# A change to a kernel

A Trainium2 kernel in raw Bass. Each change is traced through the code before it is run; then its result is given, and at the end why.

## The inputs

From the reference program:

~~~python
D_MODEL = 2048
BATCH = 1
SEQ = 128
DEPTH = 2
DEC_BATCH = 1
DEC_SEQ = 128
PAST_LEN = 128
GRID_W = 64
HEAD_DIM = 128
H_A = 6
H_B = 6
KV_B = 2
REP_B = H_B // KV_B
G_C = 4
C_GROUP = 128
W_A = H_A * HEAD_DIM
W_B = H_B * HEAD_DIM
W_C = G_C * C_GROUP
MIX_WIDTH = W_A + W_B + W_C
NA_ROWS = 8
NA_COLS = 16
WIN = 128
BLK = 128
CHUNK = 128
D_FF = -(-8 * D_MODEL // (3 * 256)) * 256
N_MOD = 6
ROPE_BASE = 10000.0
NORM_EPS = 1e-6
ATTN_SCALE = HEAD_DIM ** -0.5
Q_A = 0
K_A = Q_A + W_A
V_A = K_A + W_A
Q_B = V_A + W_A
K_B = Q_B + W_B
V_B = K_B + KV_B * HEAD_DIM
U_C = V_B + KV_B * HEAD_DIM
V_C = U_C + W_C
IN_WIDTH = V_C + W_C
kernel_name = 'hybrid_prefix_diffusion_step'
_drawn_inputs = setup_inputs
def setup_inputs(seed: int = 0) -> dict:
    key = jax.random.key(seed)
    ks = jax.random.split(key, 26)
    def nrm(k, shape, s):
        return jax.random.normal(k, shape, jnp.float32) * s
    D = D_MODEL
    return {
        'x_prompt': nrm(ks[0], (BATCH, SEQ, D), 1.0),
        'x_sample': nrm(ks[1], (DEC_BATCH, DEC_SEQ, D), 1.0),
        'cache_a_k': nrm(ks[2], (DEC_BATCH, DEPTH, H_A, PAST_LEN, HEAD_DIM), 1.0),
        'cache_a_v': nrm(ks[3], (DEC_BATCH, DEPTH, H_A, PAST_LEN, HEAD_DIM), 1.0),
        'cache_b_k': nrm(ks[4], (DEC_BATCH, DEPTH, KV_B, PAST_LEN, HEAD_DIM), 1.0),
        'cache_b_v': nrm(ks[5], (DEC_BATCH, DEPTH, KV_B, PAST_LEN, HEAD_DIM), 1.0),
        'c': nrm(ks[6], (DEC_BATCH, D), 1.0),
        'c_ctx': nrm(ks[7], (D,), 1.0),
        'mod_w': nrm(ks[8], (DEPTH, D, N_MOD * D), 0.5 * D ** -0.5),
        'mod_b': nrm(ks[9], (DEPTH, N_MOD * D), 0.02),
        'norm_mix_pre': 1.0 + nrm(ks[10], (DEPTH, D), 0.05),
        'norm_mix_post': 1.0 + nrm(ks[11], (DEPTH, D), 0.05),
        'norm_ffn_pre': 1.0 + nrm(ks[12], (DEPTH, D), 0.05),
        'norm_ffn_post': 1.0 + nrm(ks[13], (DEPTH, D), 0.05),
        'w_in': nrm(ks[14], (DEPTH, D, IN_WIDTH), D ** -0.5),
        'w_out': nrm(ks[15], (DEPTH, MIX_WIDTH, D), MIX_WIDTH ** -0.5),
        'rpb_a': nrm(ks[16], (DEPTH, H_A, 2 * NA_ROWS - 1, 2 * NA_COLS - 1), 0.3),
        'sink_b': nrm(ks[17], (DEPTH, KV_B, REP_B), 1.0),
        'gmlp_ln_g': 1.0 + nrm(ks[18], (DEPTH, W_C), 0.05),
        'gmlp_ln_b': nrm(ks[19], (DEPTH, W_C), 0.02),
        'gmlp_w': nrm(ks[20], (DEPTH, G_C, CHUNK, CHUNK), CHUNK ** -0.5),
        'gmlp_b': 1.0 + nrm(ks[21], (DEPTH, G_C, CHUNK), 0.1),
        'w_gate': nrm(ks[22], (DEPTH, D, D_FF), D ** -0.5),
        'w_up': nrm(ks[23], (DEPTH, D, D_FF), D ** -0.5),
        'w_down': nrm(ks[24], (DEPTH, D_FF, D), D_FF ** -0.5),
    }
def setup_inputs(seed=0):
    import zlib
    import numpy as np
    out = dict(_drawn_inputs(seed))
    spreads = {}
    factors = {'norm_mix_post': 2.707,
     'norm_ffn_post': 2.92,
     'rpb_a': 5.05,
     'sink_b': 8.0,
     'gmlp_ln_g': 4.256,
     'gmlp_ln_b': 8.0,
     'cache_b_k': 2.89}
    for name, (base, spread) in spreads.items():
        noise = np.random.default_rng([zlib.crc32(name.encode()), seed]).standard_normal(out[name].shape)
        drawn = base * np.exp(spread * noise) if base else spread * noise
        out[name] = __import__('jax').numpy.asarray(drawn.astype(out[name].dtype))
    for name, factor in factors.items():
        out[name] = (out[name] * factor).astype(out[name].dtype)
    return out
~~~

## The kernel

This version passes the check below. Parts that the changes do not touch are left out, as marked.

~~~python
from contextlib import ExitStack
import numpy as np
import concourse.bass as bass
from concourse import mybir
F32 = mybir.dt.float32
F32R = mybir.dt.float32r
ALU = mybir.AluOpType
ACT = mybir.ActivationFunctionType
AX_X = mybir.AxisListType.X
P = 128
D = 2048
KD = D // P
DEPTH = 2
CH = 512
ND = D // CH
NH = 6
KVB = 2
GC = 4
W_IN = 4608
W_INC = W_IN // CH
Q_A, K_A, V_A, Q_B, K_B, V_B, U_C, V_C = 0, 768, 1536, 2304, 3072, 3328, 3584, 4096
FF = 5632
FFC = FF // CH
# ... lines 24 to 28 left out
GRID = 64
KB = 2
UNIT = KD // KB
RING = 4
LEAD = 4
IN_ONE = {1: range(0, 4), 5: range(4, 8)}
IN_FIRST, IN_SECOND = {3: range(0, 4)}, {3: range(4, 8)}
LOAD_ONE = {0: [0], 1: [1], 2: [2], 3: [3], 4: [4], 5: [5], 6: [6], 7: [7]}
LOAD_FIRST, LOAD_SECOND = ({0: [j], 2: [j + 1], 4: [j + 2], 6: [j + 3]} for j in (0, 4))
MOD_INIT = 2 * ND
MOD_WIN = W_INC // 2
MOD_OUT = ND // 2
APART = 4
def turn_order(l, which):
    if l == which == 0:
        return [(s, b) for b in range(ND) for s in range(2)]
    return [(0, 0), (0, 1), (1, 0), (1, 1), (0, 2), (1, 2), (0, 3), (1, 3)]
TURN_AT = {((0,), 5): (2, 3), ((1,), 1): (4,), ((1,), 3): (5,), ((1,), 6): (6,), ((0, 1), 8): (7,)}
def scaled_by_act(l, which, i):
    return i % 2 == 1 if l == which == 0 else i in (0, 2, 5, 7)
def edge_of(l, which):
    return 2 * l + which
OUT_MODS = {3: (0, range(0, 4)), 8: (0, range(4, 8)), 13: (1, range(0, 4)), 19: (1, range(4, 8)), 24: (2, range(0, 4))}
OUT_FETCH = {4: (0, (0, 1)), 5: (0, (2, 3)), 11: (0, (4, 5)), 12: (0, (6, 7)), 16: (1, (0, 1)), 17: (1, (2, 3)),
             22: (1, (4, 5)), 23: (1, (6, 7)), 27: (2, (0, 1)), 28: (2, (2, 3)), 31: (2, (4, 5, 6, 7))}
MOD_PE = [2, 3, 4, 8, 9, 10]
MOD_DVE = [5, 6, 7, 11]
MPIECES = 2 * KD
FFN_PIECE = [104, 472]
DVE_FIRST = {5: FFN_PIECE[0] + 8, 6: FFN_PIECE[0] + 92, 7: FFN_PIECE[0] + 176, 11: FFN_PIECE[1] + 8}
def dve_piece_at(v, i):
    return DVE_FIRST[v] + 5 * i // 2
def dve_reduce_at(v):
    return dve_piece_at(v, MPIECES - 1)
DVE_PIECES = {dve_piece_at(v, i): (v, i) for v in MOD_DVE for i in range(MPIECES)}
MOD_FETCH = {g - 3: e for g, e in DVE_PIECES.items()}
MOD_REDUCE = {dve_reduce_at(v): v for v in MOD_DVE}
MOD_TAIL = {dve_reduce_at(v) + 2: v for v in MOD_DVE}
MOD_ROW = {dve_reduce_at(v) + 5: v for v in MOD_DVE}
MOD_COLS = {dve_reduce_at(v) + 8: v for v in MOD_DVE}
def dve_op(v, i, s=0):
    return (MOD_DVE.index(v) * MPIECES + i) * 2 + s
def ring_piece(m=None, j=0, v=None, i=0):
    if v is None:
        return m * UNIT + j + MPIECES * sum(d < vector_of(m) for d in MOD_DVE)
    return MOD_INIT * UNIT + MPIECES * (v - 2) + i
def vector_of(m):
    return 0 if m < MOD_INIT else MOD_PE[(m - MOD_INIT) // ND]
GELU_BEFORE = [("turn_ck", 1), ("turn", 1, 1)]
BANKS = ["A0", "A1", "B0", "B1", "M", "X0", "X1", "T"]
def attention_steps():
    def mods(*parts):
        return [(f"mod_{p}",) for p in parts]
    s = mods("first") + [("turn", 0, b) for b in range(5)] + mods("second")
    s += [("score", 0), ("gate",), ("turn_ws",), ("turn_ck", 0), ("turn_ck", 1)] + mods("tail", "first")
    s += [("score", 1)] + [("turn", 1, b) for b in range(3)] + [("soft", 0)] + mods("second")
    s += [("norm_v", 0), ("turn", 1, 3), ("turn", 1, 4), ("value", 0), ("soft", 1)] + mods("tail", "first")
    s += [("score", 2), ("norm_v", 1)] + mods("second") + [("value", 1)] + mods("tail", "first")
    s += [("score", 3), ("soft", 2), ("gate_c", 0), ("gate_c", 1)] + mods("second")
    s += [("value", 2), ("soft", 3), ("turn_c", 0), ("turn_c", 1)] + mods("tail", "first")
    s += [("value", 3)] + mods("second", "tail")
# ... lines 90 to 96 left out
QUARTER = 2 * W_INC
# ... lines 98 to 105 left out
START_FETCH = {g + 3 + h: (m, js[2 * h:2 * h + 2]) for g, (m, js) in START_MOD.items() for h in range(2)}
# ... lines 107 to 110 left out
class Plan:
    def __init__(self):
        self.unit, self.mod, self.use = 0, 0, dict.fromkeys(BANKS, 0)
        self.fills, self.fill = dict.fromkeys(BANKS, 0), {}
        self.at = {}
        self.turn_bank = 0
        self.acc_bank = 0
        self.mark(("init",))
        self.take("X0")
        self.mods(MOD_INIT)
        for l in range(DEPTH):
            self.pre(l, 0)
            self.mark((l, "win"))
            self.unit += W_INC
            self.mods(MOD_WIN)
            self.takes(["A0", "A1"], (W_INC + 1) // 2 if l else ND * W_INC // 2)
            self.takes(["B0", "B1"], W_INC // 2 if l else ND * W_INC // 2)
            self.mark((l, "att"))
            self.attention(l)
            self.mark((l, "out"))
            self.unit += ND
            self.takes(["A0", "A1", "B0", "B1"], ND // 2)
            self.mods(MOD_OUT + 1)
            self.pre(l, 1)
            for g, (_, n) in enumerate(GROUPS):
                self.mark((l, "up", g))
                self.unit += 2 * n
                self.takes(["A0", "A1", "B0", "B1", "X0", "X1"], n)
# ... lines 139 to 142 left out
                self.takes(["A0", "A1", "B0", "B1"], ND // 2)
    def mark(self, key):
        self.at[key] = (self.unit, self.mod, dict(self.use))
    def mods(self, n):
        self.mod += n
        self.takes(["M", "T"], n)
    def takes(self, banks, n):
        for b in banks:
            self.use[b] += n
            if b in ("X0", "X1", "T"):
                self.fills[b] += n
    def take(self, bank):
        self.use[bank] += 1
        self.fills[bank] += 1
        self.fill[(bank, self.use[bank] - 1)] = self.fills[bank]
        return bank, self.use[bank] - 1
    def turn(self):
        self.turn_bank ^= 1
        return self.take(("X0", "X1")[self.turn_bank])
# ... lines 162 to 164 left out
    def pre(self, l, which):
        self.mark((l, "pre", which))
        self.at[(l, "pre_uses", which)] = [self.take(f"X{i % 2}") for i in range(2 * ND)]
    def gate(self, l, which):
        self.at[(l, "gate_use", which)] = self.take("X1")
    def attention(self, l):
        uses = []
        for step in attention_steps():
# ... lines 173 to 176 left out
            elif step[0] == "score":
                banks = [self.acc() for _ in score_banks(step[1])]
            elif step[0] == "value":
                banks = [self.turn() for _ in range(2 if step[1] < 2 else 3)] + [self.acc() for _ in range(2)]
# ... lines 181 to 184 left out
            elif step[0] == "mod_first":
                self.mods(1)
            uses.append((step, banks, mine if step[0] == "mod_first" else mine - 1))
        self.at[(l, "attention")] = uses
def build_program(nc, a):
    plan = Plan()
    TOTAL = plan.unit * UNIT
# ... lines 192 to 195 left out
    with ExitStack() as ctx:
        def sem(name):
            return ctx.enter_context(nc.semaphore(name))
        def sb(name, shape, dt=F32, at=ctx):
            return at.enter_context(nc.sbuf_tensor(name, shape, dt))
        bank = {b: ctx.enter_context(nc.psum_tensor(f"bank_{b}", [P, CH], F32)) for b in BANKS}
# ... lines 202 to 207 left out
        xt_hi = sb("xt_hi", [P, KD, 2 * P], F32R)
        with ExitStack() as until_mix:
            gate_ffn = sb("gate_ffn", [P, 2, D], F32, until_mix)
        xt_lo = sb("xt_lo", [P, KD, 2 * P], F32R)
# ... lines 212 to 232 left out
        ident = sb("ident", [P, P])
# ... lines 234 to 269 left out
        PADW = 2 * GRID - 1
# ... lines 271 to 274 left out
        freed = {b: sem(f"freed_{b}") for b in BANKS}
# ... lines 276 to 300 left out
        sq_ready = sem("sq_ready")
        ms_ready = sem("ms_ready")
        rstd_ready = sem("rstd_ready")
# ... lines 304 to 336 left out
        def z_complete(engine, l):
            for b in ("A0", "A1", "B0", "B1"):
                engine.wait_ge(freed[b], plan.at[(l, "att")][2][b] + 1)
        def sq_count(l, which):
            return 8 + 16 * edge_of(l, which)
        def last_edge(l, which):
            return edge_of(l, which) == 2 * DEPTH - 1
# ... lines 344 to 349 left out
        def _(sp):
            def mod_room(q):
# ... lines 352 to 354 left out
                for v in MOD_DVE:
                    i = q - ring_piece(v=v)
                    if 0 <= i < MPIECES:
                        return sp.wait_ge(acc_step, dve_op(v, i, 1) + 1)
                sp.wait_ge(mod_used, q - MPIECES * sum(ring_piece(v=v) <= q for v in MOD_DVE) + 1)
# ... lines 360 to 374 left out
            def mod_chunk(m, l, js=range(UNIT), col=None):
                for j in js:
# ... lines 377 to 385 left out
            def both(u, w, col, m=0, l=0, behind={}, js=range(UNIT)):
                for j in js:
                    piece(u, j, w[j * KB * P:(j + 1) * KB * P, bass.ds(col, CH)])
                    if j in behind:
                        mod_chunk(m, l, behind[j])
            def first_unit(u, w, col):
                both(u, w, col, js=range(LEAD))
            def both_rest(u, w, col, m, l):
                for j in range(LEAD):
                    mod_chunk(m, l, LOAD_FIRST.get(j, []))
                both(u, w, col, m, l, LOAD_FIRST, range(LEAD, UNIT))
            def start_load(q):
                _, c, j = start_piece(q)
                piece(0, q, a["w_in"][0, j * KB * P:(j + 1) * KB * P, c * CH:(c + 1) * CH])
            for m in range(2):
                mod_chunk(m, 0, range(0, 4), start_chunk(m))
                if m == 0:
                    for q in range(LEAD):
                        start_load(q)
                mod_chunk(m, 0, range(4, 8), start_chunk(m))
            for q in range(LEAD, ND * QUARTER):
                start_load(q)
                if q in START_FETCH:
                    m, js = START_FETCH[q]
                    mod_chunk(m, 0, js, start_chunk(m))
            for q in range(ND * QUARTER, ND * QUARTER + LEAD + 1):
                if q in START_FETCH:
                    m, js = START_FETCH[q]
                    mod_chunk(m, 0, js)
            for l in range(DEPTH):
                if l:
                    u, m, _ = plan.at[(l, "win")]
                    w = a["w_in"][l]
                    both_rest(u, w, 0, m, l)
                    both(u + 1, w, CH, m, l, LOAD_SECOND)
                    for i in range(1, W_INC // 2):
                        both(i * 2 + u, w, i * 2 * CH, i + m, l, LOAD_FIRST)
                        both(i * 2 + (u + 1), w, i * 2 * CH + CH, i + m, l, LOAD_SECOND)
                    both(u + W_INC - 1, w, (W_INC - 1) * CH)
                u, m, _ = plan.at[(l, "out")]
                w = a["w_out"][l]
                first_unit(u, w, 0)
                for step, _, m_att in plan.at[(l, "attention")]:
                    if step[0] == "mod_first":
                        mod_chunk(m_att, l)
                for q in range(LEAD, ND * UNIT):
                    i, j = divmod(q, UNIT)
                    both(u + i, w, i * CH, js=[j])
                    if q in OUT_FETCH:
                        mi, js = OUT_FETCH[q]
                        mod_chunk(m + mi, l, js)
                first_unit(plan.at[(l, "up", 0)][0], a["w_gate"][l], 0)
                for g, (c0, n) in enumerate(GROUPS):
                    u, _, _ = plan.at[(l, "up", g)]
                    both(u, a["w_gate"][l], c0 * CH, js=range(0 if g else LEAD, UNIT))
# ... lines 441 to 444 left out
                    u, m, _ = plan.at[(l, "down", g)]
# ... lines 446 to 451 left out
                if l + 1 < DEPTH:
                    first_unit(plan.at[(l + 1, "win")][0], a["w_in"][l + 1], 0)
# ... lines 454 to 461 left out
        def _(pool):
# ... lines 463 to 477 left out
            load(ident[:], a["c_ident"], const_loaded)
# ... lines 479 to 493 left out
            def gate_store(l, which):
                i = 2 * l + which
                bk, n = plan.at[(l, "gate_use", which)]
# ... lines 497 to 503 left out
            def edge_powers(l, which):
                k = 1 + 4 * edge_of(l, which)
                if last_edge(l, which):
                    for s in range(2):
                        power(ms[:, s:s + 1], rstd[:, s:s + 1], ms_ready, k + s + 1, rstd_ready)
                    return
                for s in (0, 0, 1, 1):
                    k += 1
                    power(ms[:, s:s + 1], rstd[:, s:s + 1], ms_ready, k, rstd_ready)
            power(ms[:], rstd[:], ms_ready, 1, rstd_ready)
            for l in range(DEPTH):
                pool.wait_ge(xt_ready, xt_count(l, 0))
                pool.wait_ge(w_used, (plan.at[(l, "win")][0] + 4) * UNIT)
# ... lines 517 to 524 left out
                for qr in range(2):
                    for kr in range(2):
                        first = (l * NH * 3 + kr - qr + 1) * PADW + GRID - 1
                        src = bass.AP(rpb_rows.tensor, first,
# ... lines 529 to 552 left out
                for step, banks, _ in plan.at[(l, "attention")]:
                    if step in (("value", 0), ("value", 1)):
                        for b, i in banks[-2:]:
                            pool.wait_ge(filled[b], plan.fill[(b, i)])
                    elif step == ("turn_c", 0):
                        pool.wait_ge(filled[banks[0][0]], plan.fill[banks[0]])
# ... lines 559 to 561 left out
                pool.wait_ge(w_used, plan.at[(l, "down", 2)][0] * UNIT)
# ... lines 563 to 565 left out
        def _(pe):
# ... lines 567 to 570 left out
            def dense(u, pair, i, hi, lo, nk=KD, ph=0, ready=None, m=None, behind={}, first=0, last=0):
                free(pair + "0", i)
                free(pair + "1", i)
                n = nk // KB
                for js in (range(first), range(first, n - last), range(n - last, n)):
                    together = js.start == first and js.stop == n - last
                    for streams in [(0, 1)] if together else [(0,), (1,)]:
                        for j in js:
                            if streams[0] == 0:
                                pe.wait_ge(lo_ready, u * UNIT + (ph + j + 1))
                            slot = (ph + j) % RING
                            for kb in range(KB):
                                k = j * KB + kb
                                if ready:
                                    ready(k, streams)
                                mm = products(pair, k, hi, lo, slot, kb, nk, streams=streams)
                            if streams[-1] == 0:
                                if j == n - 1:
                                    mm.then_inc(half_done, 1)
                                continue
                            mm.then_inc(w_used, 1)
                            if j in behind:
                                mod(m, behind[j])
                            dve_vector(u * UNIT + ph + j)
            def dve_vector(g):
                if g in MOD_REDUCE:
                    v = MOD_REDUCE[g]
                    pe.wait_ge(acc_step, dve_op(v, MPIECES))
# ... lines 599 to 605 left out
            def products(pair, k, hi, lo, slot, kb, nk=KD, first=0, last=None, streams=(0, 1)):
                for s in streams:
                    t = slice(s * P, (s + 1) * P)
                    for n, (xs, ws_) in enumerate([(lo, whi), (hi, wlo), (hi, whi)]):
                        mm = pe.matmul(bank[f"{pair}{s}"][:], xs[:, k, t], ws_[:, slot, kb, :],
                                       start=(k == first and n == 0),
                                       stop=(k == (nk - 1 if last is None else last) and n == 2))
                return mm
            def start():
                for m in range(2):
                    mod(m)
                    mod_tail(m)
                turn_x(0, 0, 0)
                turn_x(0, 0, 1)
                use = plan.at[(0, "win")][2]
                for q in range(ND * QUARTER):
                    n, c, j = start_piece(q)
                    r = q % QUARTER
                    e = W_INC * n + c
                    pair = "AB"[e % 2]
                    if r % 2 == 0:
                        for s in range(2):
                            free(f"{pair}{s}", use[f"{pair}{s}"] + e // 2)
# ... lines 629 to 631 left out
                    for kb in range(KB):
                        mm = products(pair, j * KB + kb, xt_hi, xt_lo, q % RING, kb, first=4 * n, last=4 * n + 3)
# ... lines 634 to 636 left out
                    if n + 1 < ND and r == 6:
                        mod_tail(2 * n + 2)
                    if n + 1 < ND and r == 12:
                        mod_tail(2 * n + 3)
                        turn_x(0, 0, 2 * n + 2)
                        turn_x(0, 0, 2 * n + 3)
                mod_tail(MOD_INIT + ND - 1)
            def mod(m, js=range(UNIT)):
                if m >= MOD_INIT:
                    return mod_quarter(m, js)
                for j in js:
# ... lines 648 to 654 left out
            def mod_quarter(m, js):
                for j in js[::2]:
# ... lines 657 to 664 left out
            def mod_tail(m):
                if not mod_ends(m):
                    return
                if m == MOD_INIT + ND - 1:
                    pe.wait_ge(rsel4_ready, 1)
                    pe.wait_ge(ones_ready, 1)
                vector_turn(mod_tail_of(m), rsel if m < MOD_INIT else rsel4)
            def vector_turn(i, sel):
                pe.wait_ge(mrow_ready, i + 1)
                free("T", i)
                w = sel.shape[-1]
                for t in range(4):
                    mm = pe.matmul(bank["T"][:, w * t:w * t + w], mrow[:, t * P:(t + 1) * P], sel[:],
                                   start=True, stop=True)
                mm.then_inc(filled["T"], 1)
            def turn(b, i, tiles):
                free(b, i)
                for n, t in enumerate(tiles):
                    mm = pe.transpose(bank[b][:, n * P:(n + 1) * P], t, ident[:])
                mm.then_inc(filled[b], 1)
            def turn_x(l, which, i):
                s, b = turn_order(l, which)[i]
                pe.wait_ge(xn_ready, 8 * edge_of(l, which) + i + 1)
                turn(*plan.at[(l, "pre_uses", which)][i], [f[:, s, (4 * b + t) * P:(4 * b + t + 1) * P] for t in range(4)])
            def pre(l, which):
                done = xt_count(l, which) - 8
                def ready(k, streams):
                    if (streams, k) in TURN_AT:
                        for i in TURN_AT[(streams, k)]:
                            turn_x(l, which, i)
                    if k % 4 == 0:
                        pe.wait_ge(xt_ready, done + {(0,): 1 + k // 4, (1,): 3 + k // 4, (0, 1): 2 + k // 2}[streams])
                turn_x(l, which, 0)
                turn_x(l, which, 1)
                return ready
            def gates(l, which):
                pe.wait_ge(gate_ready, 2 * l + which + 1)
                bk, i = plan.at[(l, "gate_use", which)]
                free(bk, i)
                pe.matmul(bank[bk][0:2 * KD, 0:P], gatev[:].rearrange("p s k -> p (s k)"), ident[:],
                          start=True, stop=True).then_inc(filled[bk], 1)
            def attention(l):
                got = {}
                for step, banks, m in plan.at[(l, "attention")]:
                    kind = step[0]
                    if kind in ("mod_first", "mod_second"):
                        mod(m, range(UNIT // 2) if kind == "mod_first" else range(UNIT // 2, UNIT))
                    elif kind == "mod_tail":
                        mod_tail(m)
# ... lines 714 to 778 left out
                        read(*got[("gate_c", s)][0])
                        turn(*banks[0], [z[:, s, U_C + g * P:U_C + (g + 1) * P] for g in range(GC)])
                    if banks:
                        got[step] = banks
                return got
            pe.wait_ge(const_loaded, 16 * N_CONST)
            pe.wait_ge(freed["X0"], 1)
            for t in range(4):
                mm = pe.transpose(bank["X0"][:, t * P:(t + 1) * P], vrows[:, t, :], ident[:])
            mm.then_inc(filled["X0"], 1)
            pe.wait_ge(cond_ready, 1)
            start()
            for l in range(DEPTH):
                u, m, use = plan.at[(l, "win")]
                def pair(i, ready=None):
                    dense(i * 2 + u, "A", i + use["A0"], xt_hi, xt_lo, ready=ready, m=i + m, behind=IN_FIRST,
                          first=APART if ready else 0)
                    dense(i * 2 + (u + 1), "B", i + use["B0"], xt_hi, xt_lo, m=i + m, behind=IN_SECOND)
                    mod_tail(i + m)
                if l:
                    pair(0, pre(l, 0))
                    for i in range(1, W_INC // 2):
                        pair(i)
                    dense(u + W_INC - 1, "A", use["A0"] + W_INC // 2, xt_hi, xt_lo)
                got = attention(l)
                u, m, use = plan.at[(l, "out")]
                for step, banks in got.items():
                    if step[0] in ("value", "turn_c"):
                        for b, i in banks[-2:]:
                            read(b, i)
                for i in range(ND):
                    at = {q % UNIT: mj for q, mj in OUT_MODS.items() if q // UNIT == i}
                    def burst(k, streams):
                        if k % KB == 0 and k // KB - 1 in at:
                            mi, js = at[k // KB - 1]
                            mod(m + mi, js)
                    dense(i + u, "AB"[i % 2], i // 2 + use["AB"[i % 2] + "0"], xt_hi, xt_lo, ready=burst,
                          last=APART if i == ND - 1 else 0)
                mod(m + MOD_OUT, range(UNIT // 2, UNIT))
                mod_tail(m + MOD_OUT)
                ready = pre(l, 1)
                for g, (c0, n) in enumerate(GROUPS):
                    u, _, use = plan.at[(l, "up", g)]
                    def turn_hidden(i):
                        for s in range(2):
                            read(f"B{s}", i + use[f"B{s}"])
                            turn(f"X{s}", i + use[f"X{s}"], [hid[:, s, t * P:(t + 1) * P] for t in range(4)])
                    dense(u, "A", use["A0"], xt_hi, xt_lo, ready=None if g else ready, first=0 if g else APART)
                    for i in range(0, n - 1):
                        dense(i * 2 + (u + 1), "B", i + use["B0"], xt_hi, xt_lo)
                        dense(i * 2 + (u + 2), "A", i + (use["A0"] + 1), xt_hi, xt_lo)
                        turn_hidden(i)
                    dense(u + 2 * n - 1, "B", use["B0"] + n - 1, xt_hi, xt_lo)
# ... lines 832 to 837 left out
                    def hidden_ready(k, streams):
                        if k % 4 == 0:
                            for s in range(2):
                                read(f"X{s}", use[f"X{s}"] + k // 4)
                    u, _, use2 = plan.at[(l, "down", g)]
                    for i in range(ND):
                        p = "AB"[i % 2]
                        dense(u, p, use2[p + "0"] + i // 2, ht_hi, ht_lo, nk=4 * n, ph=2 * n * i,
                              ready=hidden_ready if i else hidden_first,
                              last=APART if g == len(GROUPS) - 1 and i == ND - 1 else 0)
        def ahead(split, u, ph=0, pieces=UNIT, between=None, leave=0, late=None):
            for j in range(pieces - leave):
                split(u, ph + LEAD + j)
                if late:
                    late(j)
                if between and j == pieces - 1 - max(leave, 1):
                    between()
# ... lines 855 to 857 left out
        def _(act):
            n_sq = [0]
            n_hi = [0]
            def split(u, ph):
# ... lines 862 to 867 left out
                if u * UNIT + ph in MOD_ROW:
                    v = MOD_ROW[u * UNIT + ph]
                    act.wait_ge(acc_read, MOD_DVE.index(v) + 1)
                    row(vector_tail(v))
            def fill_of(b, i):
                act.wait_ge(filled[b], plan.fill.get((b, i), i + 1) if isinstance(i, int) else i + 1)
            def square(src, dst):
                if n_sq[0]:
                    act.wait_ge(sq_ready, n_sq[0])
                n_sq[0] += 1
                act.activation(junk[:], src, ACT.Square, accum_out=dst).then_inc(sq_ready, 1)
# ... lines 879 to 881 left out
            def mod_row(i):
                if not mod_ends(i):
                    return
                act.wait_ge(mod_used, i * UNIT + UNIT)
                row(mod_tail_of(i))
            def row(i):
                if i:
                    act.wait_ge(filled["T"], i)
                act.copy(mrow[:], bank["M"][:]).then_inc(mrow_ready, 1)
            def pre_scale(l, which, i):
# ... lines 892 to 895 left out
                bk, n = plan.at[(l, "pre_uses", which)][i]
                fill_of(bk, n)
                if b > 1:
                    act.wait_ge(xt_ready, xt_count(l, which) - 8 + order.index((s, b - 2)) + 1)
# ... lines 900 to 904 left out
            def pre_high(l, which, i):
                s, b = turn_order(l, which)[i]
                bk, n = plan.at[(l, "pre_uses", which)][i]
                act.wait_ge(freed[bk], n + 2)
                high(xt_hi[:, 4 * b:4 * b + 4, s * P:(s + 1) * P], xtmp[:, b % 2, s])
# ... lines 910 to 915 left out
            def turnover(l, which, u, ph, pieces, use, split, m=None):
                def x_squares(s):
                    for n in range(ND):
                        act.wait_ge(x_new, 8 * edge_of(l, which) + ND * s + n + 1)
                        square(x[:, s, n * CH:(n + 1) * CH], ssx[:, s, n:n + 1])
                n = ND - 1
                if which == 0:
                    act.wait_ge(half_done, edge_of(l, which) + 1)
                    act.copy(f[:, 0, n * CH:D], bank["B0"][:]).then_inc(freed["B0"], 1)
                act.wait_ge(freed["B0"], use["B0"] + 3)
                f_square(0, n)
                if last_edge(l, which):
                    act.wait_ge(freed["B1"], use["B1"] + 3)
# ... lines 929 to 932 left out
                act.wait_ge(freed["B1"], use["B1"] + 3)
                f_square(1, n)
                if m:
                    mod_row(m)
# ... lines 937 to 950 left out
            def start():
                for m in range(2):
                    mod_row(m)
                act.wait_ge(vec_ready, 1)
                pre_pair(0, 0, 0)
                for q in range(ND * QUARTER):
                    n, r = divmod(q, QUARTER)
                    split(0, q + LEAD)
                    if n + 1 < ND and r in (5, 11):
                        mod_row(2 * n + 2 + (r == 11))
# ... lines 961 to 963 left out
                mod_row(MOD_INIT + ND - 1)
            def attention(l):
                z_complete(act, l)
                for step, banks, m in plan.at[(l, "attention")]:
                    kind = step[0]
                    if step in GELU_BEFORE:
                        s = GELU_BEFORE.index(step)
                        act.activation(z[:, s, U_C:W_IN], z[:, s, U_C:W_IN], ACT.Gelu_apprx_tanh).then_inc(gelu_ready, 1)
                    if kind == "mod_second":
                        mod_row(m)
                    elif kind in ("turn", "turn_ck", "turn_ws"):
# ... lines 975 to 977 left out
                        if b == "X0":
# ... lines 979 to 996 left out
                    elif kind == "value":
                        n = step[1]
                        s, ty = divmod(n, 2)
                        for j, (b, i) in enumerate(banks[:-2]):
                            if b == "X0":
# ... lines 1002 to 1004 left out
                        for (b, i), heads in zip(banks[-2:], (range(0, 4), range(4, 6))):
# ... lines 1006 to 1008 left out
                            high(xt_hi[:, k0:k0 + k, s * P:(s + 1) * P], four(bank[b][:])[:, 0:k, :])
                    elif kind == "turn_c":
# ... lines 1011 to 1013 left out
                        high(xt_hi[:, 12:16, s * P:(s + 1) * P], four(bank[b][:]))
            def exp_last(n):
                act.activation(esink[:, n, 0:1], nmax[:, n, 0:1], ACT.Copy).then_inc(exp_ready, 1)
            act.wait_ge(freed["X0"], 2)
            act.activation(silu_c[:].rearrange("p c t -> p (c t)"), vcols[:, 3 * P:3 * P + 2 * KD],
                           ACT.Silu).then_inc(silu_ready, 1)
            for j in range(LEAD):
                split(0, j)
            act.wait_ge(x_loaded, 32)
            for n in range(ND):
                for s in range(2):
                    square(x[:, s, n * CH:(n + 1) * CH], ssx[:, s, n:n + 1])
            start()
            for l in range(DEPTH):
                u, m, _ = plan.at[(l, "win")]
                if l:
                    ahead(split, u, late=lambda j: pre_late(l, 0, j))
                    ahead(split, u + 1, between=lambda: mod_row(m))
                    for i in range(1, W_INC // 2):
                        ahead(split, i * 2 + u)
                        ahead(split, i * 2 + (u + 1), between=lambda: mod_row(i + m))
                    ahead(split, u + W_INC - 1)
                attention(l)
                u, m, use = plan.at[(l, "out")]
                for i in range(ND):
                    ahead(split, u + i, leave=LEAD if i == ND - 1 else 0)
                    if i == ND - 1:
                        turnover(l, 0, u + i, 0, UNIT, use, split, m + MOD_OUT)
                        break
                    act.wait_ge(w_used, (u + i + 1) * UNIT)
                    b = f"{'AB'[i % 2]}0"
                    act.copy(f[:, 0, i * CH:(i + 1) * CH], bank[b][:]).then_inc(freed[b], 1)
                    for s in range(2):
                        b = f"{'AB'[i % 2]}{s}"
                        act.wait_ge(freed[b], use[b] + i // 2 + 2)
                        f_square(s, i)
                for g, (c0, n) in enumerate(GROUPS):
                    u, _, use = plan.at[(l, "up", g)]
                    def silu(u, i, first=False):
                        act.wait_ge(w_used, u * UNIT + UNIT)
                        if not (first and g == 0 and l == 0):
                            act.wait_ge(freed["B1"], i + (use["B1"] + 1))
                        for s in range(2):
                            act.activation(sil[:, s, :], bank[f"A{s}"][:], ACT.Silu).then_inc(freed[f"A{s}"], 1)
                    def hidden_high(i):
                        for s in range(2):
                            act.wait_ge(filled[f"X{s}"], i + (use[f"X{s}"] + 1))
# ... lines 1061 to 1063 left out
                    ahead(split, u, late=None if g else lambda j: pre_late(l, 1, j))
                    silu(u, 0, True)
                    for i in range(0, n - 1):
                        ahead(split, i * 2 + (u + 1))
                        ahead(split, i * 2 + (u + 2))
                        silu(i * 2 + (u + 2), i + 1)
                        hidden_high(i)
                    ahead(split, u + 2 * n - 1)
                    hidden_high(n - 1)
                    u, _, use2 = plan.at[(l, "down", g)]
                    for i in range(ND):
                        if n == 4:
                            ahead(split, u + i)
                            act.wait_ge(w_used, (u + i + 1) * UNIT)
                        else:
                            ahead(split, u, 2 * n * i, 2 * n, leave=LEAD if i == ND - 1 else 0)
# ... lines 1080 to 1091 left out
        def _(dve):
# ... lines 1093 to 1098 left out
            def split(u, ph):
# ... lines 1100 to 1107 left out
                if g in MOD_COLS:
                    vector_cols(MOD_COLS[g])
                if g in DVE_PIECES:
                    accumulate(*DVE_PIECES[g])
            def accumulate(v, i):
# ... lines 1113 to 1116 left out
                if i == 0 and MOD_DVE.index(v):
                    dve.wait_ge(acc_read, MOD_DVE.index(v))
# ... lines 1119 to 1127 left out
            def fill_of(b, i):
                dve.wait_ge(filled[b], plan.fill.get((b, i), i + 1) if isinstance(i, int) else i + 1)
            def mod_cols(i, col=None):
                if not mod_ends(i):
                    return
                if i >= MOD_INIT:
                    return vector_cols(vector_of(i))
                dve.wait_ge(filled["T"], mod_tail_of(i) + 1)
                dve.tensor_copy(modt[:, col * 8:col * 8 + 8], bank["T"][:, 0:8]).then_inc(freed["T"], 1)
            def vector_cols(v):
                dve.wait_ge(filled["T"], vector_tail(v) + 1)
                dst = modt[:, v * KD * 2:(v + 1) * KD * 2].rearrange("p (c t s) -> p c t s", c=ND, s=2)
                src = bank["T"][:, 0:KD * 2].rearrange("p (t c s) -> p c t s", c=ND, s=2)
                dve.tensor_copy(dst, src).then_inc(freed["T"], 1)
            def mean_square(sums, n_sq, c=slice(0, 2)):
                dve.wait_ge(sq_ready, n_sq)
# ... lines 1144 to 1149 left out
            def norm_vectors(l, which, ks=slice(0, KD), m=None):
                v = 3 * which
                dve.wait_ge(freed["T"], (m or mod_done(l, v + 1)) + 1)
# ... lines 1153 to 1161 left out
            def pre_scale(l, which, i):
# ... lines 1163 to 1166 left out
                bk, n = plan.at[(l, "pre_uses", which)][i]
                fill_of(bk, n)
                if b > 1:
                    dve.wait_ge(xt_ready, xt_count(l, which) - 8 + order.index((s, b - 2)) + 1)
# ... lines 1171 to 1175 left out
            def pre_low(l, which, i):
                s, b = turn_order(l, which)[i]
                t = (slice(None), slice(4 * b, 4 * b + 4), slice(s * P, (s + 1) * P))
                low(xt_lo[t], xtmp[:, b % 2, s], xt_hi[t], xt_ready)
            def turnover(l, which, u, ph, pieces, split, vectors=None):
                now, end = edge_of(l, which), last_edge(l, which)
                sq, rs = sq_count(l, which), 1 + 4 * now
                c = slice((ND - 1) * CH, D)
                def last_chunk(s):
# ... lines 1185 to 1190 left out
                    b = f"B{s}"
# ... lines 1192 to 1205 left out
                dve.wait_ge(rstd_ready, rs + 1)
                add(0)
                last_chunk(1)
                if end:
                    gated(l, which, ND - 1, 1, sq + 8)
                    mean_square(ssq, sq + 8, slice(1, 2))
                    dve.wait_ge(rstd_ready, rs + 2)
# ... lines 1213 to 1218 left out
                dve.wait_ge(rstd_ready, rs + 2)
# ... lines 1220 to 1223 left out
                dve.wait_ge(rstd_ready, rs + 3)
# ... lines 1225 to 1230 left out
                dve.wait_ge(rstd_ready, rs + 4)
# ... lines 1232 to 1245 left out
            def start():
# ... lines 1247 to 1250 left out
                for m in range(2):
                    mod_cols(m, start_chunk(m))
                part(0)
                normal(0, 0, 4, 5, 6, 7)
                for q in range(ND * QUARTER):
                    n, c, _ = start_piece(q)
                    r = q % QUARTER
                    split(0, q + LEAD)
                    if r % 2:
                        read_part(n, c, q)
                    if n + 1 < ND and r == 7:
                        mod_cols(2 * n + 2, start_chunk(2 * n + 2))
                    if n + 1 < ND and r == 13:
                        mod_cols(2 * n + 3, start_chunk(2 * n + 3))
                        part(n + 1)
                mod_cols(MOD_INIT + ND - 1)
            def read_part(n, c, q):
                dve.wait_ge(w_used, q + 1)
                for s in range(2):
                    b = f"{'AB'[(W_INC * n + c) % 2]}{s}"
# ... lines 1271 to 1280 left out
            def gate_vector(l, which):
                v = 3 * which + 2
                dve.wait_ge(freed["T"], mod_done(l, v) + 1)
# ... lines 1284 to 1286 left out
            def gates(l, which):
                if l or which:
                    dve.wait_ge(gate_stored, 16 * (2 * l + which))
                bk, i = plan.at[(l, "gate_use", which)]
                fill_of(bk, i)
                dve.tensor_copy(gate_t[:], bank[bk][0:2 * KD, 0:P]).then_inc(freed[bk], 1)
            def gated(l, which, n, s=None, n_sq=None):
# ... lines 1294 to 1296 left out
                for i in range(2) if s is None else [s]:
                    dve.wait_ge(sq_ready, n_sq or sq_count(l, which) + 2 * n + i + 1)
                    ins = dve.tensor_tensor(f[:, i, c], f[:, i, c], gate_at[which][:, i, c], ALU.mult)
                link(ins)
            def attention(l):
# ... lines 1302 to 1304 left out
                for step, banks, m in plan.at[(l, "attention")]:
                    kind = step[0]
                    if kind == "mod_tail":
                        mod_cols(m)
# ... lines 1309 to 1355 left out
                    elif kind == "value":
# ... lines 1357 to 1363 left out
                        for (b, i), heads in zip(banks[-2:], (range(0, 4), range(4, 6))):
# ... lines 1365 to 1367 left out
                            low(xt_lo[t], four(bank[b][:])[:, 0:k, :], xt_hi[t], freed[b])
# ... lines 1369 to 1389 left out
                    elif kind == "turn_c":
# ... lines 1391 to 1393 left out
                        low(xt_lo[t], four(bank[b][:]), xt_hi[t], freed[b])
# ... lines 1395 to 1401 left out
            for b in BANKS:
                dve.memset(clear[:, BANKS.index(b):BANKS.index(b) + 1], 0.0).then_inc(freed[b], 1)
            fill_of("X0", 0)
            dve.tensor_copy(vcols[:], bank["X0"][:]).then_inc(freed["X0"], 1)
# ... lines 1406 to 1408 left out
                q = slice(32 * c, 32 * c + 32)
                ins = dve.tensor_copy(rsel4[q, 2 * c:2 * c + 2], rsel[q, :])
            ins.then_inc(rsel4_ready, 1)
            dve.wait_ge(silu_ready, 1)
            dve.tensor_copy(cond[:, 0:2 * KD].rearrange("p (t c) -> p t c", c=2),
                            silu_c[:].rearrange("p c t -> p t c")).then_inc(cond_ready, 1)
            for j in range(LEAD):
                split(0, j)
            mean_square(ssx, 8)
            dve.wait_ge(rstd_ready, 1)
            normal(0, 0, 0, 1, 2, 3)
            start()
            for l in range(DEPTH):
                u, m, use = plan.at[(l, "win")]
                def pair(i):
                    ahead(split, i * 2 + u, late=None if i else lambda j: pre_late(l, 0, j))
                    read_out(i * 2 + u, i * 2 * CH, "A")
                    ahead(split, i * 2 + (u + 1))
                    read_out(i * 2 + (u + 1), i * 2 * CH + CH, "B")
                    mod_cols(i + m)
                if l:
                    for i in range(W_INC // 2):
                        pair(i)
                    ahead(split, u + W_INC - 1)
                    read_out(u + W_INC - 1, (W_INC - 1) * CH, "A")
                gate_vector(l, 0)
                attention(l)
                u, m, use = plan.at[(l, "out")]
                for i in range(ND - 1):
                    ahead(split, u + i)
                    dve.wait_ge(w_used, (u + i + 1) * UNIT)
                    b = f"{'AB'[i % 2]}1"
                    dve.tensor_copy(f[:, 1, i * CH:(i + 1) * CH], bank[b][:]).then_inc(freed[b], 1)
                    gated(l, 0, i)
                ahead(split, u + ND - 1, leave=LEAD)
                def last_mod(part):
                    if part:
                        mod_cols(m + MOD_OUT)
                        norm_vectors(l, 1)
                turnover(l, 0, u + ND - 1, 0, UNIT, split, last_mod)
                for g, (c0, n) in enumerate(GROUPS):
                    u, _, use = plan.at[(l, "up", g)]
                    def multiply(u, i):
                        dve.wait_ge(w_used, u * UNIT + UNIT)
                        dve.wait_ge(filled["X1"], i + use["X1"])
                        for s in range(2):
                            dve.wait_ge(freed[f"A{s}"], i + (use[f"A{s}"] + 2))
                            dve.tensor_tensor(hid[:, s, :], sil[:, s, :], bank[f"B{s}"][:],
                                              ALU.mult).then_inc(freed[f"B{s}"], 1)
                    def hidden_low(i, first):
                        for s in range(2):
                            dve.wait_ge(ht_hi_ready, i * 2 + (first + s + 1))
# ... lines 1461 to 1463 left out
                    first = 2 * (FFC * l + c0)
                    ahead(split, u, late=None if g else lambda j: pre_late(l, 1, j))
                    for i in range(0, n - 1):
                        ahead(split, i * 2 + (u + 1))
                        multiply(i * 2 + (u + 1), i)
                        ahead(split, i * 2 + (u + 2))
                        hidden_low(i, first)
                    ahead(split, u + 2 * n - 1)
# ... lines 1472 to 1474 left out
                    hidden_low(n - 1, first)
                    if g == 1:
                        gates(l, 1)
                    u, _, use2 = plan.at[(l, "down", g)]
                    for i in range(ND):
                        if n == 4:
                            ahead(split, u + i)
                            dve.wait_ge(w_used, (u + i + 1) * UNIT)
                        else:
                            ahead(split, u, 2 * n * i, 2 * n, leave=LEAD if i == ND - 1 else 0)
# ... lines 1485 to 1535 left out
~~~

## The check

Each version is built for the chip and then run in the instruction-level simulator with its race detector on. The run must end, and the outputs must be finite and agree with the reference within bounds. A version can fail by a data race, a semaphore race, a deadlock, NaN or inf, wrong values, a read of memory that it has not written, or a refusal by the build. The simulator fills memory that was never written with NaN and refuses most reads of bytes that still belong to an earlier tile.

## Change 1, to the kernel above

~~~diff
--- before.py
+++ after.py
@@ -694,9 +694,21 @@
                             turn_x(l, which, i)
                     if k % 4 == 0:
                         pe.wait_ge(xt_ready, done + {(0,): 1 + k // 4, (1,): 3 + k // 4, (0, 1): 2 + k // 2}[streams])
+                before = (l, 0) if which else (l - 1, 1)
+                for n in range(8, 12):
+                    pe.wait_ge(sq_ready, sq_count(*before) + n)
+                    keep_warm(4)
+                pe.wait_ge(rstd_ready, 3 + 4 * edge_of(*before))
+                keep_warm(4)
                 turn_x(l, which, 0)
                 turn_x(l, which, 1)
+                pe.wait_ge(freed["X0"], plan.at[(l, "pre_uses", which)][0][1] + 2)
+                keep_warm(8)
                 return ready
+            def keep_warm(n):
+                for i in range(n):
+                    c = CH // 2 + i % 2 * P
+                    pe.transpose(bank["T"][:, c:c + P], ident[:], ident[:])
             def gates(l, which):
                 pe.wait_ge(gate_ready, 2 * l + which + 1)
                 bk, i = plan.at[(l, "gate_use", which)]
~~~

### Trace

1. The single hunk, in two parts.
- In the TensorE `pre(l, which)`: four waits on `sq_ready` at `sq_count(*before) + 8..11`, one on `rstd_ready` at `3 + 4*edge_of(*before)`, one on `freed["X0"]`; 28 dummy transposes in all.
- New `keep_warm`: transposes of `ident` into `bank["T"][:, 256:384]` and `[:, 384:512]`, with no `free("T", ..)` and no increment.

2. Legality. A fp32 transpose of `ident[:]` with `ident[:]` into a 128-column PSUM slice has the form of `turn`. `c + P` is at most 512, inside the bank. `ident` is loaded and covered by `pe.wait_ge(const_loaded, ...)`. `pre` is called for (0,1), (1,0), (1,1), so `before` is (0,0), (0,1), (1,0), edges 0, 1, 2. No index is negative.

3. The `sq_ready` waits. `sq_count` = 8 + 16·edge gives 8, 24, 40; the waits are 16..19, 32..35, 48..51. Per edge here ScalarE issues 8 `f_square` and 8 squares of x. Counts +8..+11 are the four squares of `x[:, 0]`. `square` waits on its own previous count, so each value has one producer. Do they depend on TensorE work after the wait? They need `x_new`, which follows `dve.wait_ge(rstd_ready, rs + 1)` and `add(0)`. `turn_x(l, which, 0)` needed `xn_ready`, which comes later still in that chain. No cycle.

4. The `rstd_ready` wait. With `now` = edge of `before`, the value is `rs + 2` (3, 7, 11): the power for stream 0's new x, the second in `(0, 0, 1, 1)`. It precedes the normalisation that `turn_x` 0 waits for, so it is reachable. `freed["X0"]` at n + 2 is the value that `pre_high` already waits on; it is met once turn 0 is read, and `ready` at k = 0 needed that turn's `xt_ready` anyway. None of the waits hangs.

5. Who else touches bank T? Writer: `vector_turn`, guarded by `free("T", i)`. Readers: `mod_cols` and `vector_cols`, `dve.tensor_copy(dst, src).then_inc(freed["T"], 1)` on columns 0:32, all 128 partitions. Columns differ from 256:512, but the Trainium skill, PSUM — Partial Sum Buffer, states that a TensorE write and a VectorE read of one bank and quadrant collide even at disjoint columns. So each dummy transpose must be ordered against each such read.

6. Case `which == 1`, l = 0. TensorE runs `mod_tail(m + MOD_OUT)` directly before `pre(l, 1)`. Mods: 8 initial, then 4 + 5 attention (`mod_first` appears five times) + 3 = 12 per layer, which matches `MOD_PE` of 3 vectors × 4. For l = 0 the "out" mark has m = 17, so `m + MOD_OUT` = 19, the last chunk of vector 4; for l = 1, m = 29 and 31, the last of vector 10. So this tail fills T, and VectorE reads it in `last_mod`: `mod_cols(m + MOD_OUT)` → `vector_cols`, inside `turnover`.

7. Is that read finished before the first `keep_warm(4)`? The order on TensorE: `mrow_ready` wait, four matmuls with `filled["T"]`, wait `sq_ready >= 16`, four transposes. On ScalarE, the square of `x[:, 0]` that brings the count to 16 comes before `mod_row(m)`, whose `mrow_ready` TensorE has already awaited. So `sq_ready >= 16` is already met and says nothing about the VectorE read. The read waits only on `filled["T"]`, which fires before the transposes, hence the read is not ordered after them. Nor is it before them: the increment reaching 16 precedes the fill that the read depends on, so it cannot carry the read's completion. Could the read wait on something that follows the first four transposes? The next TensorE increments are `filled["X0"]` of `turn_x` 0 and later; `norm_vectors(l, 1)` follows the copy and feeds the scaling of that turn. The position of `vectors(part)` in `turnover` is in left-out lines (1192 to 1245). Unless it sits behind a `fill_of` of the turn, the read and transposes 1–4 are unordered; even behind turn 0's fill, it would then meet the final `keep_warm(8)` unless `freed["X0"]` covers it, which needs the scaling to follow the read.

8. Case (1,0). The last T fill is vector 7, at 280 + 77 + 2 = 359, read at 365, far before the end of the FFN (layer 1 starts near 368 + 32 = 400). That read precedes VectorE's later increments that TensorE awaits; this call is ordered.

9. Bits: the transposes clear T's written-bits, but `vector_turn` uses `start=True, stop=True`, so values are unaffected.

10. Weighing. No hang, no illegal operand, no wrong data. The exposed spot is bank T at `pre(0, 1)`: four unguarded TensorE writes straight after `filled["T"]`, beside the VectorE `vector_cols` read, with no `freed["T"]` wait. The doubt is the unseen placement of that read and whether the detector tracks by bank. The forecast is a PSUM bank race.

Verdict before the run: it fails with a data race (chance of passing: 27 in 100).

### Result

The version failed with a data race.

~~~text
PsumBankConflict: PSUM bank conflict (core 0): DVE READ(bank_T) and the earlier PE WRITE(bank_T) both use PSUM bank 7, partitions 0-31, and nothing orders them: the earlier instruction is PE instruction #1844 and engine DVE is only synchronized with PE instructions through #1825.
Prior Instruction I-4808 :  PE Matmult out=[dt.float32@bank_T_set+256:[[512, 128], [1, 128]]] in=[dt.float32@ident_set:[[128, 128], [1, 128]], dt.float32@ident_set:[[128, 128], [1, 128]]] start_tensor_calc=True stop_tensor_calc=True is_transpose=True tile_size=(128, 128) tile_position=(0, 0) 
Current Instruction I-18308 : DVE TensorCopy wait:S[filled_T]>=11 out=[dt.float32@modt_set+128:[[384, 128], [1, 32]]] in=[dt.float32@bank_T_set:[[512, 128], [2, 4], [8, 4], [1, 2]]]  update:S[freed_T]++1
~~~

## Why change 1 failed

Another version passed the same check. Against the failing version (the hunks that bear on the fault; 6 others are left out):

~~~diff
--- before.py
+++ after.py
@@ -694,21 +693,9 @@
                             turn_x(l, which, i)
                     if k % 4 == 0:
                         pe.wait_ge(xt_ready, done + {(0,): 1 + k // 4, (1,): 3 + k // 4, (0, 1): 2 + k // 2}[streams])
-                before = (l, 0) if which else (l - 1, 1)
-                for n in range(8, 12):
-                    pe.wait_ge(sq_ready, sq_count(*before) + n)
-                    keep_warm(4)
-                pe.wait_ge(rstd_ready, 3 + 4 * edge_of(*before))
-                keep_warm(4)
                 turn_x(l, which, 0)
                 turn_x(l, which, 1)
-                pe.wait_ge(freed["X0"], plan.at[(l, "pre_uses", which)][0][1] + 2)
-                keep_warm(8)
                 return ready
-            def keep_warm(n):
-                for i in range(n):
-                    c = CH // 2 + i % 2 * P
-                    pe.transpose(bank["T"][:, c:c + P], ident[:], ident[:])
             def gates(l, which):
                 pe.wait_ge(gate_ready, 2 * l + which + 1)
                 bk, i = plan.at[(l, "gate_use", which)]
~~~

`keep_warm` issues `pe.transpose(bank["T"][:, c:c + P], ident[:], ident[:])` with no `free("T", ...)` before it. In `pre(0, 1)` these writes follow `mod_tail(m + MOD_OUT)`, whose `vector_turn` increments `filled["T"]`. VectorE's `vector_cols` waits only on `filled["T"]`, then copies `bank["T"][:, 0:KD * 2]`.

The message names this pair. I-4808 writes `bank_T_set+256`, which is `c = CH // 2` at even `i`. I-18308 waits on `filled_T >= 11` and writes `modt_set+128` = 4 × 32, so vector 4. The count fits: 8 initial tails plus vectors 2, 3, 4 make 11. VectorE is synchronized with PE only through #1825. If that is the fill, #1844 is likely the 19th dummy transpose, in the group behind the `rstd_ready` wait. None of the waits between the fill and it is on `freed["T"]`.

The deciding rule is in the message and in the Trainium skill, PSUM — Partial Sum Buffer: two engines must be ordered per bank and quadrant, even at disjoint columns (here 0:32 against 256:384). The hunk shown deletes `keep_warm` and its waits, so the write itself is gone: a cure, not a silenced check. By that page, an overlap in time on a chip raises `PSUM_COLLISION` and the copy can read wrong values into `modt` (not run).

The trace in hindsight. Steps 5 to 7 decided it: the bank-and-quadrant rule, `m + MOD_OUT` = 19 as the last chunk of vector 4, and the read guarded by `filled["T"]` alone. Step 8 has a false number: a layer spans 368 pieces (`FFN_PIECE` is 104 and 472), so layer 1 starts at 368, not near 400, and the read at 365 lies three pieces before the end of the FFN, not far before it. That does not change the cause.

The result settles both doubts of step 10. The checker tracks by bank, and the `vector_cols` read is synchronized with PE only through #1825, so it does not sit behind a turn's fill. Step 7 pointed at the first four transposes; the reported one is likely the 19th, unordered for the same reason.

Step 7 (place of `vectors(part)`), step 3 (order of the squares) and step 8 (whether the read at 365 is ordered before the transposes) rested on left-out lines; the run failed before step 8's case.

To carry over. When dummy TensorE writes are added into unused columns of a PSUM bank, list every VectorE or ScalarE read or write of that bank in the quadrants they write, near the insertion point or not, and check that a wait that covers its completion precedes the dummy write, or that it waits on an increment attached to the dummy write or to a later TensorE matmul or transpose. A wait on the fill semaphore orders the read only after the fill, not against later writes.
